# A change to a kernel

A Trainium2 kernel in Tile for eight cores. Each change is traced through the code before it is run; then its result is given, and at the end why.

## The inputs

From the reference program:

~~~python
D_MODEL = 1024
BATCH = 1
SEQ = 1024
DEPTH = 1
SB_HEADS = 8
SB_HEAD_DIM = 64
SB_WIDTH = SB_HEADS * SB_HEAD_DIM
Q_BLOCK = 128
CONV_GROUPS = 8
CONV_GROUP_DIM = 64
CONV_WIDTH = CONV_GROUPS * CONV_GROUP_DIM
CONV_KSIZE = 3
N_BRANCHES = 2
N_GROUPS = 4
EXPERTS_PER_GROUP = 8
N_EXPERTS = N_GROUPS * EXPERTS_PER_GROUP
TOP_K_IN_GROUP = 2
D_EXPERT = 256
NORM_EPS = 1e-6
IN_SIZES = (SB_WIDTH, SB_WIDTH, SB_WIDTH, CONV_WIDTH, CONV_WIDTH, CONV_WIDTH, D_MODEL, D_MODEL)
IN_PROJ_WIDTH = sum(IN_SIZES)
IN_SPLITS = tuple(int(s) for s in np.cumsum(IN_SIZES)[:-1])
kernel_name = "hybrid_stickbreak_shortconv_hmoe"
_drawn_inputs = setup_float32
def setup_float32(seed: int = 0) -> dict:
    key = jax.random.key(0)
    ks = jax.random.split(key, 20)
    f32 = jnp.float32
    nrm = lambda k, shape, fan_in: jax.random.normal(k, shape, f32) * (fan_in ** -0.5)
    gain = lambda k, shape: 1.0 + 0.05 * jax.random.normal(k, shape, f32)
    return {
        "x": jax.random.normal(ks[0], (BATCH, SEQ, D_MODEL), f32),
        "norm_mix_g": gain(ks[1], (DEPTH, D_MODEL)),
        "w_in": nrm(ks[2], (DEPTH, D_MODEL, IN_PROJ_WIDTH), D_MODEL),
        "q_norm_g": gain(ks[3], (DEPTH, SB_HEAD_DIM)),
        "k_norm_g": gain(ks[4], (DEPTH, SB_HEAD_DIM)),
        "conv_w": nrm(ks[5], (DEPTH, CONV_KSIZE, CONV_WIDTH), CONV_KSIZE),
        "w_sb_branch": nrm(ks[6], (DEPTH, SB_WIDTH, D_MODEL), SB_WIDTH),
        "w_conv_branch": nrm(ks[7], (DEPTH, CONV_WIDTH, D_MODEL), CONV_WIDTH),
        "w_out": nrm(ks[8], (DEPTH, D_MODEL, D_MODEL), D_MODEL),
        "norm_ffn_g": gain(ks[9], (DEPTH, D_MODEL)),
        "w_router_group": nrm(ks[10], (DEPTH, D_MODEL, N_GROUPS), D_MODEL),
        "b_router_group": 0.01 * jax.random.normal(ks[11], (DEPTH, N_GROUPS), f32),
        "w_router_expert": nrm(ks[12], (DEPTH, D_MODEL, N_EXPERTS), D_MODEL),
        "b_router_expert": 0.01 * jax.random.normal(ks[13], (DEPTH, N_EXPERTS), f32),
        "w_gate_e": nrm(ks[14], (DEPTH, N_EXPERTS, D_MODEL, D_EXPERT), D_MODEL),
        "w_up_e": nrm(ks[15], (DEPTH, N_EXPERTS, D_MODEL, D_EXPERT), D_MODEL),
        "w_down_e": nrm(ks[16], (DEPTH, N_EXPERTS, D_EXPERT, D_MODEL), D_EXPERT),
    }
def setup_float32(seed=0):
    import zlib
    import numpy as np
    out = dict(_drawn_inputs(seed))
    spreads = {}
    factors = {'q_norm_g': 2.741, 'k_norm_g': 3.267, 'b_router_group': 4.12, 'b_router_expert': 3.675}
    for name, (base, spread) in spreads.items():
        noise = np.random.default_rng([zlib.crc32(name.encode()), seed]).standard_normal(out[name].shape)
        drawn = base * np.exp(spread * noise) if base else spread * noise
        out[name] = __import__('jax').numpy.asarray(drawn.astype(out[name].dtype))
    for name, factor in factors.items():
        out[name] = (out[name] * factor).astype(out[name].dtype)
    return out
def setup_inputs():
    return {k: jnp.asarray(v).astype(jnp.bfloat16) for k, v in setup_float32(0).items()}
~~~

## The kernel

This version passes the check below.

~~~python
import numpy as np
import ml_dtypes
from concourse import mybir
import concourse.bass as bass
BF = mybir.dt.bfloat16
F32 = mybir.dt.float32
U32 = mybir.dt.uint32
ACT = mybir.ActivationFunctionType
ALU = mybir.AluOpType
AX = mybir.AxisListType
GROUPS = [list(range(8))]
C = 24
HC = C // 2
NE = 4
EC = NE * C
EPS = 1e-6
BIG = 1e30
def input_shard_spec():
    cores = ("core_a", "core_b", "hbm")
    return {
        "x": (None, cores, None),
        "w_gate_e": (None, cores, None, None),
        "w_up_e": (None, cores, None, None),
        "w_down_e": (None, cores, None, None),
    }
def _consts():
    i = np.arange(128)
    ident = np.eye(128)
    maskneg = np.where(i[None, :] < i[:, None], 0.0, -BIG)
    s1 = (i[None, :] == i[:, None] + 1) * 1.0
    s2 = (i[None, :] == i[:, None] + 2) * 1.0
    c1 = (i[None, :] + 128 == i[:, None] + 1) * 1.0
    c2 = (i[None, :] + 128 == i[:, None] + 2) * 1.0
    upper = (i[:, None] < i[None, :]) * 1.0
    iota32 = np.broadcast_to(np.arange(32)[None, :], (128, 32))
    iotac = np.broadcast_to(np.arange(1, C + 1)[None, :], (128, C))
    t = np.concatenate([ident, maskneg, s1, s2, c1, c2, upper, iota32, iotac], axis=1)
    return np.ascontiguousarray(t.astype(ml_dtypes.bfloat16))
def kernel(tc, ins, outs):
    nc = tc.nc
    out = outs[0]
    x_d = ins["x"][0]
    w_in = ins["w_in"][0]
    pid = nc.sync.partition_id()
    with tc.manual_schedule(engines={mybir.EngineType.SP, mybir.EngineType.PE, mybir.EngineType.Activation,
                                     mybir.EngineType.DVE, mybir.EngineType.Pool}), \
            tc.sbuf_pool(name="per", bufs=1) as per, tc.sbuf_pool(name="wk", bufs=2) as wk:
        pha_cm = tc.sbuf_pool(name="pha", bufs=1)
        pha = pha_cm.__enter__()
        wka_cm = tc.sbuf_pool(name="wka", bufs=2)
        wka = wka_cm.__enter__()
        cst_np = _consts()
        cst_d = nc.inline_tensor(cst_np, name="cst_tab")
        cst = per.tile([128, cst_np.shape[1]], BF, name="cst")
        xo = per.tile([128, 1024], BF, name="xo")
        nc.sync.dma_start(out=xo[:], in_=x_d[:, :])
        ident_t = per.tile([128, 256], BF, name="ident_t")
        nc.scalar.dma_start(out=ident_t[:], in_=cst_d[:, 0:256])
        gm = per.tile([128, 8], BF, name="gm")
        nc.scalar.dma_start(out=gm[:], in_=ins["norm_mix_g"][0].rearrange("(k p) -> p k", p=128))
        ident = ident_t[:, 0:128]
        maskneg = ident_t[:, 128:256]
        sh = [ident, cst[:, 256:384], cst[:, 384:512]]
        ca = [None, cst[:, 512:640], cst[:, 640:768]]
        upper = cst[:, 768:896]
        iota32 = cst[:, 896:928]
        iotac = cst[:, 928:928 + C]
        idf = per.tile([128, 128], F32, name="idf")
        nc.gpsimd.tensor_copy(idf[:], ident)
        nhalf = per.tile([128, 16], F32, name="nhalf")
        nc.gpsimd.memset(nhalf[:], -0.5)
        warm = per.tile([128, 1], F32, name="warm")
        nc.gpsimd.memset(warm[:], 0.0)
        nc.scalar.activation(warm[:], warm[:], ACT.Sigmoid)
        wq = pha.tile([128, 8, 3, 64], BF, name="wq")
        w2 = pha.tile([128, 8, 448], BF, name="w2")
        for j in range(3):
            nc.sync.dma_start(out=wq[:, :, j, :],
                              in_=w_in[:, bass.ds(pid * 64 + 512 * j, 64)].rearrange("(k p) c -> p k c", p=128))
        ssx = per.tile([128, 2], F32, name="ssx")
        rxo = per.tile([128, 2], F32, name="rxo")
        rxg = per.tile([128, 8, 2], F32, name="rxg")
        xTo = [pha.tile([128, 4, 128], BF, name=f"xTo{i}") for i in range(2)]
        xg = [pha.tile([128, 8, 4, 128], BF, name=f"xg{i}") for i in range(2)]
        with tc.psum_pool(name="ps0", bufs=2) as ps0:
            for i in range(2):
                pt0 = ps0.tile([128, 4, 128], BF, name="pt0")
                for k in range(4):
                    nc.tensor.transpose(pt0[:, k, :], xo[:, (4 * i + k) * 128:(4 * i + k + 1) * 128], ident)
                nc.vector.tensor_tensor(xTo[i][:], pt0[:],
                                        gm[:, 4 * i:4 * i + 4].unsqueeze(2).to_broadcast([128, 4, 128]), ALU.mult)
        junk = wka.tile([128, 1024], BF, name="junk")
        nc.scalar.activation(junk[:], xo[:], ACT.Square, accum_out=ssx[:, 0:1])
        nc.vector.tensor_scalar(rxo[:, 0:1], ssx[:, 0:1], 1.0 / 1024, EPS, ALU.mult, ALU.add)
        with tc.collective(replica_groups=GROUPS, shared_outs=[xg[0][:], xg[1][:], rxg[:]], sems=3) as cc:
            def gather(dst, src, i):
                return cc.remote_dma_broadcast_einops(dst, src, remote_sem=cc.sems[i], repeat="R p f -> S p R f")
            inc = [0, 0, 0]
            inc[0] = gather(xg[0][:].rearrange("p r k c -> p r (k c)"), xTo[0][:].rearrange("p k c -> p (k c)"), 0)
            nc.gpsimd.tensor_tensor(rxo[:, 1:2], rxo[:, 0:1], nhalf[:, 0:1], ALU.pow)
            inc[2] = gather(rxg[:], rxo[:], 2)
            inc[1] = gather(xg[1][:].rearrange("p r k c -> p r (k c)"), xTo[1][:].rearrange("p k c -> p (k c)"), 1)
            nc.gpsimd.tensor_copy(w2[0:1, 0, 0:1], rxo[0:1, 0:1])
            cc.wait_inc(cc.sems[0], inc[0], acquire=[xg[0][:]])
            cc.wait_inc(cc.sems[1], inc[1], acquire=[xg[1][:]])
            cc.wait_inc(cc.sems[2], inc[2], acquire=[rxg[:]])
        gq = per.tile([64, 2], BF, name="gq")
        nc.scalar.dma_start(out=gq[:, 0:1], in_=ins["q_norm_g"].rearrange("o d -> d o"))
        nc.scalar.dma_start(out=gq[:, 1:2], in_=ins["k_norm_g"].rearrange("o d -> d o"))
        for j in range(3):
            nc.sync.dma_start(out=w2[:, :, j * 64:(j + 1) * 64],
                              in_=w_in[:, bass.ds(pid * 64 + 1536 + 512 * j, 64)].rearrange("(k p) c -> p k c", p=128))
        for j in range(2):
            nc.sync.dma_start(out=w2[:, :, 192 + j * 128:192 + (j + 1) * 128],
                              in_=w_in[:, bass.ds(pid * 128 + 3072 + 1024 * j, 128)].rearrange("(k p) c -> p k c", p=128))
        nc.sync.dma_start(out=cst[:], in_=cst_d[:, :])
        cw = pha.tile([128, 3, 64], BF, name="cw")
        nc.sync.dma_start(
            out=cw[:],
            in_=ins["conv_w"][0][:, bass.ds(pid * 64, 64)].unsqueeze(0).to_broadcast([128, 3, 64]),
        )
        wr = per.tile([128, 8, 36], BF, name="wr")
        nc.sync.dma_start(out=wr[:, :, 0:4], in_=ins["w_router_group"][0].rearrange("(k p) n -> p k n", p=128))
        nc.sync.dma_start(out=wr[:, :, 4:36], in_=ins["w_router_expert"][0].rearrange("(k p) n -> p k n", p=128))
        g2 = per.tile([128, 8], BF, name="g2")
        nc.sync.dma_start(out=g2[:], in_=ins["norm_ffn_g"][0].rearrange("(k p) -> p k", p=128))
        br = per.tile([128, 36], BF, name="br")
        nc.sync.dma_start(out=br[:, 0:4], in_=ins["b_router_group"][:, :].to_broadcast([128, 4]))
        nc.sync.dma_start(out=br[:, 4:36], in_=ins["b_router_expert"][:, :].to_broadcast([128, 32]))
        wbr = per.tile([128, 8, 1024], BF, name="wbr")
        nc.sync.dma_start(out=wbr[0:64, :, :], in_=ins["w_sb_branch"][0].rearrange("(h p) n -> p h n", p=64))
        nc.sync.dma_start(out=wbr[64:128, :, :], in_=ins["w_conv_branch"][0].rearrange("(h p) n -> p h n", p=64))
        wo = per.tile([128, 8, 1024], BF, name="wo")
        nc.sync.dma_start(out=wo[:], in_=ins["w_out"][0].rearrange("(k p) n -> p k n", p=128))
        wg = per.tile([128, NE, 8, 256], BF, name="wg")
        wu = per.tile([128, NE, 8, 256], BF, name="wu")
        wd = per.tile([128, NE, 2, 1024], BF, name="wd")
        for e in range(NE):
            nc.sync.dma_start(out=wg[:, e], in_=ins["w_gate_e"][0, e].rearrange("(k p) f -> p k f", p=128))
            nc.sync.dma_start(out=wu[:, e], in_=ins["w_up_e"][0, e].rearrange("(k p) f -> p k f", p=128))
            nc.sync.dma_start(out=wd[:, e], in_=ins["w_down_e"][0, e].rearrange("(k p) n -> p k n", p=128))
        gqf = per.tile([64, 2], F32, name="gqf")
        gqk = per.tile([64, 1], F32, name="gqk")
        vv = pha.tile([128, 8, 64], BF, name="vv")
        pj = pha.tile([128, 8, 3, 64], BF, name="pj")
        qn = pha.tile([128, 8, 2, 64], BF, name="qn")
        qT = pha.tile([64, 1024], BF, name="qT")
        kT = pha.tile([64, 1024], BF, name="kT")
        sg = per.tile([128, 8, 256], BF, name="sg")
        so = per.tile([128, 8, 128], BF, name="so")
        gt = per.tile([128, 8, 256], BF, name="gt")
        ro = per.tile([128, 8, 128], BF, name="ro")
        x1 = per.tile([128, 1024], F32, name="x1")
        g2f = per.tile([128, 8], F32, name="g2f")
        wrf = per.tile([128, 8, 36], F32, name="wrf")
        with tc.psum_pool(name="pst", bufs=1) as pst, tc.psum_pool(name="psq", bufs=4) as psq, \
                tc.psum_pool(name="psz", bufs=2) as psz, tc.psum_pool(name="psn", bufs=1) as psn:
            qp = {}
            ams = {}
            for u in range(4):
                qp[u] = psq.tile([128, 2, 192], F32, name="qp")
            for i in range(2):
                for t in range(8):
                    for k in range(4):
                        nc.tensor.matmul(qp[t // 2][:, t % 2, :], xg[i][:, t, k, :],
                                         wq[:, 4 * i + k].rearrange("p j c -> p (j c)"),
                                         start=(i == 0 and k == 0 and t % 2 == 0),
                                         stop=(i == 1 and k == 3 and t % 2 == 1))
            sns = {}
            def stage_na(u):
                pp = qp[u]
                ts = slice(2 * u, 2 * u + 2)
                qk = wka.tile([128, 2, 2, 64], F32, name="qk", bufs=4)
                nc.vector.tensor_copy(qk[:].rearrange("p t j c -> p t (j c)"), pp[:, :, 0:128])
                qkv = qk[:]
                sn = wka.tile([128, 2, 2], F32, name="sn", bufs=4)
                jk = wka.tile([128, 4, 64], F32, name="jk", bufs=4)
                for i in range(2):
                    for j in range(2):
                        nc.vector.scalar_tensor_tensor(jk[:, 2 * i + j], qkv[:, i, j], 1.0, qkv[:, i, j], ALU.mult, ALU.mult,
                                                       accum_out=sn[:, i, j:j + 1])
                em_ = wka.tile([128, 2], F32, name="em_", bufs=4)
                nc.vector.tensor_scalar(em_[:], rxg[:, ts, 0], 64.0 * EPS, None, ALU.mult)
                nc.vector.tensor_tensor(sn[:], sn[:], em_[:].unsqueeze(2).to_broadcast([128, 2, 2]), ALU.add)
                nc.gpsimd.tensor_tensor(sn[:], sn[:], nhalf[:, 0:4].rearrange("p (a b) -> p a b", a=2), ALU.pow)
                for i in range(2):
                    nc.scalar.mul(vv[:, 2 * u + i, :], pp[:, i, 128:192], rxg[:, 2 * u + i, 1:2])
                sns[u] = (qkv, sn)
            def stage_nb(u):
                qkv, sn = sns[u]
                ts = slice(2 * u, 2 * u + 2)
                nc.vector.tensor_tensor(qn[:, ts], qkv, sn[:].unsqueeze(3).to_broadcast([128, 2, 2, 64]), ALU.mult)
                pq = psn.tile([64, 2, 2, 128], BF, name="pq")
                for i in range(2):
                    for j in range(2):
                        nc.tensor.transpose(pq[:, j, i, :], qn[:, 2 * u + i, j, :], ident)
                cs = slice(u * 256, (u + 1) * 256)
                nc.scalar.mul(qT[:, cs], pq[:, 0].rearrange("p i c -> p (i c)"), gqk[:, 0:1])
                nc.vector.tensor_copy(kT[:, cs], pq[:, 1].rearrange("p i c -> p (i c)"))
            def stage_z(t):
                L = (t + 1) * 128
                omb = wka.tile([128, 1024], F32, name="omb", bufs=3)
                for n0 in range(0, L, 512):
                    n1 = min(L, n0 + 512)
                    last = n1 == L
                    zp = psz.tile([128, 512], F32, name="zp")
                    nc.tensor.matmul(zp[:, 0:n1 - n0], qT[:, t * 128:L], kT[:, n0:n1], start=True, stop=not last)
                    if last:
                        nc.tensor.matmul(zp[:, L - 128 - n0:L - n0], ident, maskneg, start=False, stop=True)
                    nc.scalar.activation(omb[:, n0:n1], zp[:, 0:n1 - n0], ACT.Sigmoid, scale=-1.0)
                cum = wka.tile([128, 1025], F32, name="cum", bufs=2)
                nc.gpsimd.memset(cum[:, L:L + 1], 1.0)
                nc.vector.tensor_tensor_scan(cum[:, 0:L][:, ::-1], omb[:, 0:L][:, ::-1],
                                             omb[:, 0:L][:, ::-1], 1.0, ALU.mult, ALU.bypass)
                am = wka.tile([128, 1024], BF, name="am", bufs=6)
                nc.gpsimd.tensor_tensor(am[:, 0:L], cum[:, 1:L + 1], cum[:, 0:L], ALU.subtract)
                ams[t] = am
            aTs = {}
            def stage_va(t):
                am = ams[t]
                pa = pst.tile([128, 8, 128], BF, name="pt")
                for j in range(t + 1):
                    nc.tensor.transpose(pa[:, j, :], am[:, j * 128:(j + 1) * 128], ident)
                aT = wka.tile([128, 8, 128], BF, name="aT")
                nc.vector.tensor_copy(aT[:, 0:t + 1], pa[:, 0:t + 1])
                aTs[t] = aT
            def stage_vb(t):
                aT = aTs[t]
                po = psz.tile([128, 512], F32, name="zp")
                for j in range(t + 1):
                    nc.tensor.matmul(po[0:64, 0:128], vv[:, j, :], aT[:, j, :], start=(j == 0), stop=(j == t))
                nc.scalar.copy(so[0:64, t, :], po[0:64, 0:128])
            def stage_b(t):
                pp = psq.tile([128, 192], F32, name="qp")
                for k in range(8):
                    nc.tensor.matmul(pp[:], xg[k // 4][:, t, k % 4, :], w2[:, k, 0:192], start=(k == 0), stop=(k == 7))
                nc.scalar.mul(pj[:, t].rearrange("p j c -> p (j c)"), pp[:], rxg[:, t, 1:2])
            def stage_g(t):
                pp = psq.tile([128, 256], F32, name="qp")
                for k in range(8):
                    nc.tensor.matmul(pp[:], xg[k // 4][:, t, k % 4, :], w2[:, k, 192:448], start=(k == 0), stop=(k == 7))
                nc.scalar.activation(sg[:, t, :], pp[:], ACT.Sigmoid, scale=rxg[:, t, 1:2])
            cu = pha.tile([128, 8, 64], BF, name="cu")
            cws = pha.tile([128, 3, 8, 64], BF, name="cws")
            yb = pha.tile([128, 8, 64], BF, name="yb")
            def stage_c(i):
                if i == 0:
                    nc.vector.tensor_tensor(cu[:], pj[:, :, 1, :], pj[:, :, 2, :], ALU.mult)
                    for j in range(3):
                        nc.vector.tensor_tensor(cws[:, j], cu[:], cw[:, j:j + 1, :].to_broadcast([128, 8, 64]),
                                                ALU.mult)
                elif i == 1:
                    py = psq.tile([128, 512], F32, name="qp")
                    pyv = py[:].rearrange("p (t c) -> p t c", t=8)
                    for s in range(3):
                        nc.tensor.matmul(pyv, sh[s], cws[:, 2 - s], start=(s == 0), stop=False)
                    for s in (1, 2):
                        nc.tensor.matmul(pyv[:, 1:8, :], ca[s], cws[:, 2 - s, 0:7, :], start=False, stop=(s == 2))
                    nc.vector.tensor_tensor(yb[:], pyv, pj[:, :, 0, :], ALU.mult)
                else:
                    pyt = psn.tile([128, 8, 128], BF, name="pq")
                    for t in range(8):
                        nc.tensor.transpose(pyt[64:128, t, :], yb[:, t, :], ident)
                    nc.vector.tensor_copy(so[64:128], pyt[64:128])
            def stage_w(_):
                nc.gpsimd.tensor_copy(g2f[:], g2[:])
                nc.gpsimd.tensor_tensor(wrf[:], wr[:], g2f[:].unsqueeze(2).to_broadcast([128, 8, 36]), ALU.mult)
            nc.vector.tensor_copy(gqf[:], gq[:])
            nc.vector.tensor_scalar(gqk[:], gqf[:, 0:1], gqf[:, 1:2], 8.0, ALU.mult, ALU.mult)
            order = ("na0 na1 b0 na2 b1 nb0 z0 z1 na3 b2 nb1 z2 z3 b3 nb2 z4 b4 va0 nb3 z5 b5 vb0 va1 b6 z6 vb1 va2 "
                     "b7 z7 vb2 g0 va3 g1 vb3 c0 g2 g3 va4 c1 g4 vb4 w0 g5 c2 g6 va5 g7 vb5 va6 vb6 va7 vb7")
            stages = {"na": stage_na, "nb": stage_nb, "z": stage_z, "va": stage_va, "vb": stage_vb, "b": stage_b,
                      "g": stage_g, "c": stage_c, "w": stage_w}
            for item in order.split():
                stages[item[:-1]](int(item[-1]))
        with tc.collective(replica_groups=GROUPS, shared_outs=[gt[:], ro[:]], sems=2) as cc:
            s0, s1 = cc.sems
            i0 = cc.remote_dma_broadcast_einops(gt[:], sg[:], remote_sem=s0, rearrange="R p S f -> S p R f")
            i1 = cc.remote_dma_broadcast_einops(ro[:], so[:], remote_sem=s1, rearrange="R p S f -> S p R f")
            cc.wait_inc(s0, i0, acquire=[gt[:]])
            cc.wait_inc(s1, i1, acquire=[ro[:]])
        wka_cm.__exit__(None, None, None)
        pha_cm.__exit__(None, None, None)
        phb_cm = tc.sbuf_pool(name="phb", bufs=1, reuse_waits="tile")
        phb = phb_cm.__enter__()
        ss2 = per.tile([128, 2], F32, name="ss2")
        x1s = phb.tile([128, 1024], BF, name="x1s")
        x1T = phb.tile([128, 8, 128], F32, name="x1T")
        lg = per.tile([128, 40], F32, name="lg")
        with tc.psum_pool(name="psa", bufs=1) as psa, tc.psum_pool(name="psb", bufs=2) as psb:
            mg = phb.tile([128, 1024], BF, name="mg")
            pA = psa.tile([128, 1024], F32, name="pA")
            pB = psa.tile([128, 1024], F32, name="pB")
            for n in range(2):
                ns = slice(n * 512, (n + 1) * 512)
                for h in range(8):
                    nc.tensor.matmul(pA[:, ns], ro[0:64, h, :], wbr[0:64, h, ns], start=(h == 0), stop=(h == 7))
                    nc.tensor.matmul(pB[:, ns], ro[64:128, h, :], wbr[64:128, h, ns], start=(h == 0), stop=(h == 7))
                ma = wk.tile([128, 512], BF, name="ma")
                mb = wk.tile([128, 512], BF, name="mb")
                gv = gt[:, 4 * n:4 * n + 4, :].rearrange("p r (j c) -> p r j c", j=2)
                nc.vector.tensor_tensor(ma[:].rearrange("p (r c) -> p r c", r=4),
                                        pA[:, ns].rearrange("p (r c) -> p r c", r=4), gv[:, :, 0, :], ALU.mult)
                nc.vector.tensor_tensor(mb[:].rearrange("p (r c) -> p r c", r=4),
                                        pB[:, ns].rearrange("p (r c) -> p r c", r=4), gv[:, :, 1, :], ALU.mult)
                nc.vector.tensor_tensor(mg[:, ns], ma[:], mb[:], ALU.add)
            pm = psb.tile([128, 8, 128], BF, name="pm")
            mT = phb.tile([128, 8, 128], BF, name="mT")
            for k in range(8):
                nc.tensor.transpose(pm[:, k, :], mg[:, k * 128:(k + 1) * 128], ident)
            nc.scalar.copy(mT[:, 0:4], pm[:, 0:4])
            nc.vector.tensor_copy(mT[:, 4:8], pm[:, 4:8])
            for n in range(2):
                ns = slice(n * 512, (n + 1) * 512)
                px = psb.tile([128, 512], F32, name="px")
                for k in range(8):
                    nc.tensor.matmul(px[:], mT[:, k, :], wo[:, k, ns], start=(k == 0), stop=(k == 7))
                nc.vector.tensor_tensor(x1[:, ns], px[:], xo[:, ns], ALU.add)
                junk2 = wk.tile([128, 512], BF, name="junk2")
                nc.scalar.activation(junk2[:], x1[:, ns], ACT.Square, accum_out=ss2[:, n:n + 1])
            r2 = per.tile([128, 1], F32, name="r2")
            nc.vector.tensor_tensor(r2[:], ss2[:, 0:1], ss2[:, 1:2], ALU.add)
            nc.vector.tensor_scalar(r2[:], r2[:], 1.0 / 1024, EPS, ALU.mult, ALU.add)
            nc.gpsimd.tensor_tensor(r2[:], r2[:], nhalf[:, 0:1], ALU.pow)
            for n in range(2):
                p1 = psa.tile([128, 1024], F32, name="pA" if n == 0 else "pB")
                for k in range(4):
                    nc.tensor.transpose(p1[:, k * 128:(k + 1) * 128], x1[:, (4 * n + k) * 128:(4 * n + k + 1) * 128], idf[:])
                if n == 0:
                    nc.scalar.copy(x1T[:, 0:4], p1[:, 0:512].rearrange("p (k c) -> p k c", k=4))
                else:
                    nc.vector.tensor_copy(x1T[:, 4:8], p1[:, 0:512].rearrange("p (k c) -> p k c", k=4))
            pl = psb.tile([128, 512], F32, name="px")
            for k in range(8):
                nc.tensor.matmul(pl[:, 0:36], x1T[:, k, :], wrf[:, k, :], start=(k == 0), stop=(k == 7))
            nc.scalar.mul(x1s[:], x1[:], r2[:, 0:1])
            nc.vector.memset(lg[:, 4:8], -BIG)
            nc.vector.scalar_tensor_tensor(lg[:, 0:4], pl[:, 0:4], r2[:, 0:1], br[:, 0:4], ALU.mult, ALU.add)
            nc.vector.scalar_tensor_tensor(lg[:, 8:40], pl[:, 4:36], r2[:, 0:1], br[:, 4:36], ALU.mult, ALU.add)
        gmx = per.tile([128, 8], F32, name="gmx")
        gix = per.tile([128, 8], U32, name="gix")
        nc.vector.max(gmx[:], lg[:, 0:8])
        nc.vector.max_index(gix[:], gmx[:], lg[:, 0:8])
        gif = per.tile([128, 1], F32, name="gif")
        nc.vector.tensor_copy(gif[:], gix[:, 0:1])
        pen = per.tile([128, 4], F32, name="pen")
        nc.vector.tensor_scalar(pen[:], iota32[:, 0:4], gif[:, 0:1], -BIG, ALU.not_equal, ALU.mult)
        em = per.tile([128, 4, 8], F32, name="em")
        nc.vector.tensor_tensor(em[:], lg[:, 8:40].rearrange("p (g e) -> p g e", g=4),
                                pen[:].unsqueeze(2).to_broadcast([128, 4, 8]), ALU.add)
        emv = em[:].rearrange("p g e -> p (g e)")
        emx = per.tile([128, 8], F32, name="emx")
        eix = per.tile([128, 8], U32, name="eix")
        nc.vector.max(emx[:], emv)
        nc.vector.max_index(eix[:], emx[:], emv)
        eif = per.tile([128, 2], F32, name="eif")
        nc.vector.tensor_copy(eif[:], eix[:, 0:2])
        M1 = per.tile([128, 32], BF, name="M1")
        M2 = per.tile([128, 32], BF, name="M2")
        MM = per.tile([128, 32], BF, name="MM")
        nc.vector.tensor_scalar(M1[:], iota32, eif[:, 0:1], None, ALU.is_equal)
        nc.vector.tensor_scalar(M2[:], iota32, eif[:, 1:2], None, ALU.is_equal)
        nc.vector.tensor_tensor(MM[:], M1[:], M2[:], ALU.add)
        gd = per.tile([128, 4], F32, name="gd")
        nc.vector.tensor_scalar(gd[:], lg[:, 0:4], gmx[:, 0:1], None, ALU.subtract)
        nc.scalar.activation(gd[:], gd[:], ACT.Sigmoid, scale=-1.0)
        nc.vector.reciprocal(gd[:], gd[:])
        gw = per.tile([128, 1], F32, name="gw")
        nc.vector.tensor_reduce(gw[:], gd[:], AX.X, ALU.add)
        nc.vector.tensor_scalar(gw[:], gw[:], -4.0, None, ALU.add)
        nc.vector.reciprocal(gw[:], gw[:])
        ed = per.tile([128, 2], F32, name="ed")
        nc.vector.tensor_tensor(ed[:, 0:1], emx[:, 0:1], emx[:, 1:2], ALU.subtract)
        nc.vector.tensor_tensor(ed[:, 1:2], emx[:, 1:2], emx[:, 0:1], ALU.subtract)
        nc.scalar.activation(ed[:], ed[:], ACT.Sigmoid)
        nc.vector.tensor_scalar(ed[:], ed[:], gw[:, 0:1], None, ALU.mult)
        We = per.tile([128, 32], F32, name="We")
        nc.vector.tensor_scalar(We[:], M1[:], ed[:, 0:1], None, ALU.mult)
        nc.vector.scalar_tensor_tensor(We[:], M2[:], ed[:, 1:2], We[:], ALU.mult, ALU.add)
        P = phb.tile([128, 32, C], BF, name="P")
        Pw = phb.tile([128, 32, C], BF, name="Pw")
        CT = phb.tile([EC, 8, 128], BF, name="CT")
        sd = [phb.tile([128, 8, 4, EC], BF, name=f"sd{i}") for i in range(2)]
        rd = [phb.tile([128, 8, 4, EC], BF, name=f"rd{i}") for i in range(2)]
        with tc.psum_pool(name="psd", bufs=2) as psd, tc.psum_pool(name="psp", bufs=2) as psp:
            pc = psp.tile([128, 512], F32, name="pc")
            nc.tensor.matmul(pc[:, 0:32], upper, MM[:], start=True, stop=True)
            posm = per.tile([128, 32], BF, name="posm")
            nc.vector.scalar_tensor_tensor(posm[:], pc[:, 0:32], 1.0, MM[:], ALU.add, ALU.mult)
            nc.vector.tensor_tensor(P[:], iotac.unsqueeze(1).to_broadcast([128, 32, C]),
                                    posm[:].unsqueeze(2).to_broadcast([128, 32, C]), ALU.is_equal)
            Pf = P[:].rearrange("p e s -> p (e s)")
            for k in range(8):
                pd = psd.tile([128, 1024], F32, name="pd")
                NS = 32 * C
                nc.tensor.matmul(pd[:, 0:512], x1s[:, k * 128:(k + 1) * 128], Pf[:, 0:512], start=True, stop=True)
                nc.tensor.matmul(pd[:, 512:NS], x1s[:, k * 128:(k + 1) * 128], Pf[:, 512:NS], start=True, stop=True)
                dst = sd[k // 4][:, :, k % 4, :]
                srcv = pd[:, 0:NS].rearrange("p (r f) -> p r f", r=8)
                if k % 2 == 0:
                    nc.scalar.mul(dst, srcv, g2f[:, k:k + 1])
                else:
                    nc.vector.tensor_scalar(dst, srcv, g2f[:, k:k + 1], None, ALU.mult)
            with tc.collective(replica_groups=GROUPS, shared_outs=[rd[0][:], rd[1][:]], sems=2) as cc:
                incs = []
                for i in range(2):
                    incs.append(cc.remote_dma_broadcast_einops(
                        rd[i][:].rearrange("p r k f -> p r (k f)"), sd[i][:].rearrange("p r k f -> p r (k f)"),
                        remote_sem=cc.sems[i], rearrange="R p S f -> S p R f"))
                for i in range(2):
                    cc.wait_inc(cc.sems[i], incs[i], acquire=[rd[i][:]])
            nc.gpsimd.tensor_tensor(Pw[:], P[:], We[:].unsqueeze(2).to_broadcast([128, 32, C]), ALU.mult)
            Pwf = Pw[:].rearrange("p e s -> p (e s)")
            pct = psp.tile([128, 8, 128], BF, name="pct")
            for r in range(8):
                nc.tensor.transpose(pct[0:EC, r, :], Pwf[:, r * EC:(r + 1) * EC], ident)
            nc.vector.tensor_copy(CT[:], pct[0:EC])
        Y = phb.tile([8 * HC, 8, 1024], BF, name="Y")
        rY = phb.tile([8 * HC, 8, 1024], BF, name="rY")
        NT = 8 * C
        with tc.psum_pool(name="psg", bufs=2) as psg, tc.psum_pool(name="psy", bufs=2) as psy:
            for e in range(NE):
                pg = psg.tile([128, 2, NT], F32, name="pg")
                pu = psg.tile([128, 2, NT], F32, name="pu")
                for (pz, wz) in ((pg, wg), (pu, wu)):
                    for ft in range(2):
                        for k in range(8):
                            rhs = rd[k // 4][:, :, k % 4, e * C:(e + 1) * C].rearrange("p r (b a) -> p b r a", b=2)
                            nc.tensor.matmul(pz[:, ft, :].rearrange("p (b r a) -> p b r a", b=2, r=8),
                                             wz[:, e, k, ft * 128:(ft + 1) * 128], rhs,
                                             start=(k == 0), stop=(k == 7))
                sgm = wk.tile([128, 2, NT], F32, name="sgm")
                nc.scalar.activation(sgm[:], pg[:], ACT.Sigmoid)
                nc.vector.tensor_tensor(sgm[:], sgm[:], pg[:], ALU.mult)
                av = wk.tile([128, 2, NT], BF, name="av")
                nc.vector.tensor_tensor(av[:], sgm[:], pu[:], ALU.mult)
                for b in range(2):
                    py2 = psy.tile([128, 1024], F32, name="py2")
                    for n in range(2):
                        for ft in range(2):
                            nc.tensor.matmul(py2[0:8 * HC, n * 512:(n + 1) * 512],
                                             av[:, ft, b * 8 * HC:(b + 1) * 8 * HC],
                                             wd[:, e, ft, n * 512:(n + 1) * 512], start=(ft == 0), stop=(ft == 1))
                    nc.scalar.copy(Y[:, 2 * e + b, 0:512], py2[0:8 * HC, 0:512])
                    nc.vector.tensor_copy(Y[:, 2 * e + b, 512:1024], py2[0:8 * HC, 512:1024])
            with tc.collective(replica_groups=GROUPS, shared_outs=[rY[:]], sems=1) as cc:
                inc = cc.remote_dma_broadcast_einops(rY[:], Y[:], remote_sem=cc.sems[0],
                                                     rearrange="R (S a) b n -> S (b a) R n", sizes={"a": HC})
                cc.wait_inc(cc.sems[0], inc, acquire=[rY[:]])
        fin = phb.tile([128, 1024], BF, name="fin")
        ev = phb.tile([128, 8, 1024], BF, name="ev")
        with tc.psum_pool(name="psf", bufs=2) as psf:
            for n in range(2):
                ns = slice(n * 512, (n + 1) * 512)
                pf = psf.tile([128, 512], F32, name="pf")
                for r in range(8):
                    nc.tensor.matmul(pf[:], CT[:, r, :], rY[:, r, ns], start=(r == 0), stop=(r == 7))
                nc.vector.tensor_tensor(fin[:, ns], pf[:], x1[:, ns], ALU.add)
        with tc.collective(replica_groups=GROUPS, shared_outs=[ev[:]], sems=1) as cc:
            inc = cc.remote_dma_broadcast_einops(ev[:], fin[:], remote_sem=cc.sems[0], repeat="R p f -> S p R f")
            cc.wait_inc(cc.sems[0], inc, acquire=[ev[:]])
        nc.sync.dma_start(out=out[0].rearrange("(r p) f -> p r f", p=128), in_=ev[:])
        phb_cm.__exit__(None, None, None)
~~~

## The check

Each version is built for the chip and then run in the instruction-level simulator with its race detector on. The run must end, and the outputs must be finite and agree with the reference within bounds. A version can fail by a data race, a semaphore race, a deadlock, NaN or inf, wrong values, a read of memory that it has not written, or a refusal by the build. The simulator fills memory that was never written with NaN and refuses most reads of bytes that still belong to an earlier tile. Tile gives a tile its slot at its first write; tiles of one tag take their slots in the order in which the code first writes them, while other ready work may be reordered; a deadlock over slots is found when the kernel is built.

## Change 1, to the kernel above

~~~diff
--- before.py
+++ after.py
@@ -140,12 +140,14 @@
             nc.sync.dma_start(out=wu[:, e], in_=ins["w_up_e"][0, e].rearrange("(k p) f -> p k f", p=128))
             nc.sync.dma_start(out=wd[:, e], in_=ins["w_down_e"][0, e].rearrange("(k p) n -> p k n", p=128))
         gqf = per.tile([64, 2], F32, name="gqf")
-        gqk = per.tile([64, 1], F32, name="gqk")
+        gqk = per.tile([64, 2], F32, name="gqk")
         vv = pha.tile([128, 8, 64], BF, name="vv")
         pj = pha.tile([128, 8, 3, 64], BF, name="pj")
         qn = pha.tile([128, 8, 2, 64], BF, name="qn")
-        qT = pha.tile([64, 1024], BF, name="qT")
-        kT = pha.tile([64, 1024], BF, name="kT")
+        qkT = pha.tile([64, 2, 1024], BF, name="qkT")
+        qT = qkT[:, 0, :]
+        kT = qkT[:, 1, :]
+        eps64 = pha.tile([128, 8], F32, name="eps64")
         sg = per.tile([128, 8, 256], BF, name="sg")
         so = per.tile([128, 8, 128], BF, name="so")
         gt = per.tile([128, 8, 256], BF, name="gt")
@@ -170,33 +172,29 @@
             def stage_na(u):
                 pp = qp[u]
                 ts = slice(2 * u, 2 * u + 2)
-                qk = wka.tile([128, 2, 2, 64], F32, name="qk", bufs=4)
-                nc.vector.tensor_copy(qk[:].rearrange("p t j c -> p t (j c)"), pp[:, :, 0:128])
-                qkv = qk[:]
                 sn = wka.tile([128, 2, 2], F32, name="sn", bufs=4)
-                jk = wka.tile([128, 4, 64], F32, name="jk", bufs=4)
+                jk = wka.tile([128, 4, 64], BF, name="jk", bufs=4)
                 for i in range(2):
                     for j in range(2):
-                        nc.vector.scalar_tensor_tensor(jk[:, 2 * i + j], qkv[:, i, j], 1.0, qkv[:, i, j], ALU.mult, ALU.mult,
-                                                       accum_out=sn[:, i, j:j + 1])
-                em_ = wka.tile([128, 2], F32, name="em_", bufs=4)
-                nc.vector.tensor_scalar(em_[:], rxg[:, ts, 0], 64.0 * EPS, None, ALU.mult)
-                nc.vector.tensor_tensor(sn[:], sn[:], em_[:].unsqueeze(2).to_broadcast([128, 2, 2]), ALU.add)
+                        nc.scalar.activation(jk[:, 2 * i + j], pp[:, i, 64 * j:64 * j + 64], ACT.Square,
+                                             accum_out=sn[:, i, j:j + 1])
+                nc.vector.tensor_tensor(sn[:], sn[:], eps64[:, ts].unsqueeze(2).to_broadcast([128, 2, 2]), ALU.add)
                 nc.gpsimd.tensor_tensor(sn[:], sn[:], nhalf[:, 0:4].rearrange("p (a b) -> p a b", a=2), ALU.pow)
                 for i in range(2):
                     nc.scalar.mul(vv[:, 2 * u + i, :], pp[:, i, 128:192], rxg[:, 2 * u + i, 1:2])
-                sns[u] = (qkv, sn)
+                sns[u] = sn
             def stage_nb(u):
-                qkv, sn = sns[u]
+                sn = sns[u]
+                pp = qp[u]
                 ts = slice(2 * u, 2 * u + 2)
-                nc.vector.tensor_tensor(qn[:, ts], qkv, sn[:].unsqueeze(3).to_broadcast([128, 2, 2, 64]), ALU.mult)
+                nc.vector.tensor_tensor(qn[:, ts], pp[:, :, 0:128].rearrange("p t (j c) -> p t j c", j=2),
+                                        sn[:].unsqueeze(3).to_broadcast([128, 2, 2, 64]), ALU.mult)
                 pq = psn.tile([64, 2, 2, 128], BF, name="pq")
                 for i in range(2):
                     for j in range(2):
                         nc.tensor.transpose(pq[:, j, i, :], qn[:, 2 * u + i, j, :], ident)
-                cs = slice(u * 256, (u + 1) * 256)
-                nc.scalar.mul(qT[:, cs], pq[:, 0].rearrange("p i c -> p (i c)"), gqk[:, 0:1])
-                nc.vector.tensor_copy(kT[:, cs], pq[:, 1].rearrange("p i c -> p (i c)"))
+                nc.vector.tensor_tensor(qkT[:, :, u * 256:(u + 1) * 256], pq[:].rearrange("p j i c -> p j (i c)"),
+                                        gqk[:].unsqueeze(2).to_broadcast([64, 2, 256]), ALU.mult)
             def stage_z(t):
                 L = (t + 1) * 128
                 omb = wka.tile([128, 1024], F32, name="omb", bufs=3)
@@ -231,10 +229,13 @@
                     nc.tensor.matmul(po[0:64, 0:128], vv[:, j, :], aT[:, j, :], start=(j == 0), stop=(j == t))
                 nc.scalar.copy(so[0:64, t, :], po[0:64, 0:128])
             def stage_b(t):
-                pp = psq.tile([128, 192], F32, name="qp")
+                if t < 2:
+                    pp = psz.tile([128, 512], F32, name="zp")[:, 0:192]
+                else:
+                    pp = psq.tile([128, 192], F32, name="qp")[:]
                 for k in range(8):
-                    nc.tensor.matmul(pp[:], xg[k // 4][:, t, k % 4, :], w2[:, k, 0:192], start=(k == 0), stop=(k == 7))
-                nc.scalar.mul(pj[:, t].rearrange("p j c -> p (j c)"), pp[:], rxg[:, t, 1:2])
+                    nc.tensor.matmul(pp, xg[k // 4][:, t, k % 4, :], w2[:, k, 0:192], start=(k == 0), stop=(k == 7))
+                nc.scalar.mul(pj[:, t].rearrange("p j c -> p (j c)"), pp, rxg[:, t, 1:2])
             def stage_g(t):
                 pp = psq.tile([128, 256], F32, name="qp")
                 for k in range(8):
@@ -266,11 +267,13 @@
                 nc.gpsimd.tensor_copy(g2f[:], g2[:])
                 nc.gpsimd.tensor_tensor(wrf[:], wr[:], g2f[:].unsqueeze(2).to_broadcast([128, 8, 36]), ALU.mult)
             nc.vector.tensor_copy(gqf[:], gq[:])
-            nc.vector.tensor_scalar(gqk[:], gqf[:, 0:1], gqf[:, 1:2], 8.0, ALU.mult, ALU.mult)
-            order = ("na0 na1 b0 na2 b1 nb0 z0 z1 na3 b2 nb1 z2 z3 b3 nb2 z4 b4 va0 nb3 z5 b5 vb0 va1 b6 z6 vb1 va2 "
-                     "b7 z7 vb2 g0 va3 g1 vb3 c0 g2 g3 va4 c1 g4 vb4 w0 g5 c2 g6 va5 g7 vb5 va6 vb6 va7 vb7")
+            nc.vector.memset(gqk[:, 1:2], 1.0)
+            nc.vector.tensor_scalar(gqk[:, 0:1], gqf[:, 0:1], gqf[:, 1:2], 8.0, ALU.mult, ALU.mult)
+            order = ("na0 na1 b0 na2 b1 nb0 na3 z0 b2 z1 nb1 b3 z2 z3 nb2 b4 z4 nb3 va0 b5 z5 vb0 va1 b6 vb1 z6 va2 "
+                     "b7 vb2 g0 va3 z7 g1 vb3 c0 g2 va4 g3 vb4 c1 g4 va5 w0 g5 c2 vb5 g6 va6 g7 vb6 va7 vb7")
             stages = {"na": stage_na, "nb": stage_nb, "z": stage_z, "va": stage_va, "vb": stage_vb, "b": stage_b,
                       "g": stage_g, "c": stage_c, "w": stage_w}
+            nc.vector.tensor_scalar(eps64[:], rxg[:, :, 0], 64.0 * EPS, None, ALU.mult)
             for item in order.split():
                 stages[item[:-1]](int(item[-1]))
         with tc.collective(replica_groups=GROUPS, shared_outs=[gt[:], ro[:]], sems=2) as cc:
~~~

### Trace

**Step 1. Hunks in order.**
- Hunk 1: `gqk` grows to [64, 2]. `qT` and `kT` become slices of one tile `qkT` [64, 2, 1024], and `eps64` [128, 8] F32 is added in `pha`.
- Hunk 2, `stage_na`: the copy `qk` and `em_` go. ACT squares straight from PSUM `pp`, and `jk` becomes BF.
- Hunk 2, `stage_nb`: DVE reads `qp[u]` in PSUM, and one DVE multiply fills `qkT`.
- Hunk 3, `stage_b`: t = 0, 1 take a `zp` tile; the rest keep `qp`.
- Hunk 4: a memset of `gqk[:, 1:2]`, a new `order`, and the `eps64` write before the loop.

**Step 2. Names: who writes first?**
`eps64` is written by `nc.vector.tensor_scalar(eps64[:], rxg[:, :, 0], 64.0 * EPS, ...)` before the stage loop. Its first reader is na0's add, also on DVE. `rxg` has passed `cc.wait_inc(cc.sems[2], inc[2], acquire=[rxg[:]])`.

`gqk` column 1 comes from the memset and column 0 from the `tensor_scalar`. Both precede nb0. These same-engine read-after-writes need a semaphore on DVE, and Tile generates it from the tracked tile accesses. Every column read has a writer.

**Step 3. Arithmetic of the norm.**
Formerly sn = sum of squares + 64·EPS·`rxg[:, t, 0]`. Now `eps64[:, ts]` holds that same product for t = 2u and 2u+1, broadcast over j. For u = 0 the columns are 0 and 1; for u = 3 they are 6 and 7.

Does the bf16 `jk` cost precision? `jk` is never read. `accum_out` goes to the F32 `sn`, and the Trainium skill's activation-table page says the accumulator adds fp32 results, so the narrow output does not enter the sum. Each `sn[:, i, j]` has its own ACTIVATE over 64 elements, `64*j:64*j+64`; j = 0 is q (0..63) and j = 1 is k (64..127). The values match.

**Step 4. The multiply into `qkT`.**
`pq` is [64, 2, 2, 128] as (j, i, c). The rearrange "p j i c -> p j (i c)" gives [64, 2, 256]. The destination `qkT[:, :, u * 256:(u + 1) * 256]` is [64, 2, 256], and `gqk` is broadcast to the same shape. j = 0 is scaled by 8·gq·gk, j = 1 by 1.0, which is the old pair of operations. u = 3 fills 768..1023. Then `qT = qkT[:, 0, :]` is [64, 1024], and z slices it as before.

**Step 5. Operand legality.**
In nb, `pp[:, :, 0:128].rearrange("p t (j c) -> p t j c", j=2)` has steps 192, 64, 1: three free dims. `sn` is in SBUF, so there is only one PSUM tensor input. The second multiply has `pq` in PSUM (bf16 read) and `gqk` in SBUF; again one. Outputs `qn` and `qkT` are in SBUF, so the 4-byte PSUM write rule does not apply. ACT reads PSUM F32 and writes SBUF. All operands start at partition 0. GpSimd touches only `sn` and `nhalf`, both in SBUF. Legal throughout.

**Step 6. Can ACT and DVE meet on one `qp` bank?**
na(u) ends with ACT reads `nc.scalar.mul(vv[...], pp[:, i, 128:192], ...)`. nb(u) has DVE reading columns 0:128 of the same bank. The chain through `sn` orders the squares before nb, but not the `vv` multiplies. The PSUM page of the Trainium skill counts read against read as a collision. Tile's tracker serializes any same-bank pair of two engines within a tensor, and both accesses are to the tile `qp[u]`, with the ACT reads earlier in the code. DVE therefore waits for them.

**Step 7. Slots of `qp` (4).**
`qp[0..3]` fill all four and now live until nb(u). The later tiles in code order are b2, b3, b4, b5, and so on.
- b2 takes slot 0, whose last reader is nb0: "nb0 na3 z0 b2".
- b3 comes after nb1's read of `qp[1]`: "nb1 b3".
- b4 comes after nb2's read of `qp[2]`: "nb2 b4".
- b5 comes after nb3's read of `qp[3]`: "nb3 va0 b5".

Would b0 or b1 have blocked? They precede nb0, but the branch `if t < 2` sends them to `zp`. From b6 on, each tile reuses one whose last read was issued earlier, and c1's `py` is read by DVE in the same stage. No wait points forward.

**Step 8. Slots of `zp` (2).**
b0 takes slot 0 and b1 slot 1, each [128, 512] F32, one bank. z0 needs slot 0, released by b0's `nc.scalar.mul`, which ACT issues ahead of z0's Sigmoid. z1 follows b1 the same way. z4 uses two chunks (512 and 128), each read at once. vb tiles are read by `nc.scalar.copy(so...)`. Each group begins with `start=True` in its own bank; b0 also has `start=(k == 0)`.

**Step 9. Order string.**
Counts: na 4, nb 4, b 8, z 8, va 8, vb 8, g 8, c 3, w 1; all present.

Data needs:
- z0 and z1 read `kT` to 256 after nb0.
- z2 and z3 come after nb1, z4 and z5 after nb2, z6 and z7 after nb3.
- vb0 comes after na3, so `vv` is whole.
- c0 follows b7, and c2 follows c1.
- va6 follows z6, and va7 follows z7.

Is `am` (6 slots) overrun? z0..z5 take six. z6 needs va0 done and z7 needs va1; both appear earlier. `aT` (2) alternates va(t), vb(t), with every va(t) after vb(t-1). `pq` (1): nb(u+1) waits for the DVE read of nb(u), and c2's `pyt` waits for nb3's.

**Step 10. Cross-engine cycles.**
PE up to nb0 runs the `qp` groups, b0 and b1. ACT runs na0, na1, b0, na2, b1, and each waits only on PE or loaded data; na no longer has ACT wait on DVE. DVE's na0 add waits on ACT squares, Pool's pow on DVE, nb0 on Pool. PE's nb0 transposes wait on DVE `qn`, and z0 on DVE `qkT`. All edges run backward in code order, so no cycle forms.

**Step 11. Space.**
`qk` (4 × 1 KiB) and `em_` go and `jk` halves; the additions are tens of bytes. PSUM pools are unchanged at 1 + 4 + 2 + 1 = 8 banks.

**Step 12. Weighing.**
No fault remains. The riskiest new access is nb's DVE read of `qp[u]` beside ACT's `vv` reads and ahead of slot reuse by b2..b5. It is closed by the tracker's same-bank ordering and by the placement "nb0 ... b2", "nb1 b3", "nb2 b4", "nb3 va0 b5", with `if t < 2` sparing b0 and b1. The forecast is a pass.

Verdict before the run: it passes the check (chance of passing: 91 in 100).

### Result

The version passed the check.

## Why change 1 passed

A near version deadlocked:

~~~text
concourse.bass_interp.DeadlockException: Deadlock detected!
Tile qp_326 (needed by I-327, InstMatmult from kernel.py::234) is waiting for a slot of tag 'qp' (without tag= or offset=, a tile's tag is its name) of pool 'psq' (bufs=4); all of that tag's slots are held by qp_231, qp_232, qp_233, qp_234.
If the tiles on a line above must be live at the same time, raise bufs= for their tag or give some of them another tag.
Core 0, ins I-328, InstMatmult from kernel.py::234 deadlocked waiting for instruction I-327, InstMatmult from kernel.py::234 to start in instruction I-328
[cut]
~~~

From that version to this one:

~~~diff
--- before.py
+++ after.py
@@ -230,8 +230,11 @@
                 nc.scalar.copy(so[0:64, t, :], po[0:64, 0:128])
             def stage_b(t):
-                pp = psq.tile([128, 192], F32, name="qp")
+                if t < 2:
+                    pp = psz.tile([128, 512], F32, name="zp")[:, 0:192]
+                else:
+                    pp = psq.tile([128, 192], F32, name="qp")[:]
                 for k in range(8):
-                    nc.tensor.matmul(pp[:], xg[k // 4][:, t, k % 4, :], w2[:, k, 0:192], start=(k == 0), stop=(k == 7))
-                nc.scalar.mul(pj[:, t].rearrange("p j c -> p (j c)"), pp[:], rxg[:, t, 1:2])
+                    nc.tensor.matmul(pp, xg[k // 4][:, t, k % 4, :], w2[:, k, 0:192], start=(k == 0), stop=(k == 7))
+                nc.scalar.mul(pj[:, t].rearrange("p j c -> p (j c)"), pp, rxg[:, t, 1:2])
             def stage_g(t):
                 pp = psq.tile([128, 256], F32, name="qp")
~~~

The easiest place to break is the `qp` tag of `psq`, with `bufs=4`. `qp[0]` to `qp[3]` fill all four slots, and the change makes `stage_nb` read `pp = qp[u]` straight from PSUM, so each slot stays held until its nb. `order` puts b0 and b1 before nb0.

The line that keeps it right is `if t < 2:` in `stage_b`, which takes a `zp` tile for those two. The later ones follow a release: b2 after nb0, b3 after nb1, b4 after nb2, b5 after nb3.

The near version took `qp` for every `stage_b`. Its message says `qp_326` waits while all slots are held by `qp_231` to `qp_234`; `qp_326` is likely b0's tile.

The message is cut, but the code gives a likely ring. PE's b0 needs a slot that only nb0's DVE multiply frees. On DVE that multiply stands behind na2's add, which needs na2's ACT squares. Those stand on ACT behind b0's `nc.scalar.mul(pj[...])`, which needs PE's b0.

With `zp`, b0 waits for no nb, so the ring is open. The deciding rule, from the message and the code: a tile needs a free slot of its tag, and that slot's release must not depend on the waiting instruction.

The trace in hindsight. The forecast was right. Step 7 decided it: it asked whether b0 and b1 would have blocked, and closed that with `if t < 2`; Step 10 then found no cycle. The near version's deadlock bears out the question, although the trace did not spell out the ring through ACT's b0 multiply and na2's squares. The pass settles the question of the `zp` slots in Step 8. Nothing printed says that the check looks for two reads that meet on one bank, so the order on the `qp` bank in Step 6 rests on Tile's tracking; no run on a chip is shown.

To carry over. When a change makes a later stage read a PSUM tile directly instead of an early copy, list every tile of that tag first written between the two stages, and check that each gets a slot whose release does not wait, through any engine's queue, on that very tile.
